# A change to a kernel

A Trainium2 kernel in raw Bass. Each change is traced through the code before it is run; then its result is given, and at the end why.

## The inputs

From the reference program:

~~~python
D_MODEL = 1024
BATCH = 1
SEQ = 4096
DEPTH = 1
CHUNK = 64
N_MIXERS = 4
HEAD_DIM = 64
W_MIX = D_MODEL
N_HEADS = W_MIX // HEAD_DIM
N_KV_HEADS = 4
KV_W = N_KV_HEADS * HEAD_DIM
SWA_WINDOW = 128
SWA_PREV_CHUNKS = SWA_WINDOW // CHUNK - 1
CHUNK_PREV = 8
REL_CLIP = 128
CONV_WIDTH = 3
N_MEM = 256
MEM_HEADS = 4
MEM_HEAD_DIM = 128
MEM_W = MEM_HEADS * MEM_HEAD_DIM
BRANCH_W = W_MIX + MEM_W
DECAY_LORA = 64
ICLR_LORA = 64
RWKV_HEADS = N_HEADS
RWKV_HEAD_DIM = HEAD_DIM
GN_EPS = 64e-5
NORM_EPS = 1e-6
NEG_INF = -1e30
P_A = 3 * W_MIX
P_B = W_MIX + 2 * KV_W
P_C = 3 * W_MIX
P_D = 3 * W_MIX + DECAY_LORA + ICLR_LORA
P_MIX = (P_A, P_B, P_C, P_D)
kernel_name = 'interleaved_chunk_causal_hybrid_trunk'
_drawn_inputs = setup_inputs
def setup_inputs(seed: int = 0) -> dict:
    key = jax.random.key(seed)
    ks = jax.random.split(key, 26)
    f32 = jnp.float32
    def nrm(k, shape, scale):
        return jax.random.normal(k, shape, f32) * scale
    n_a, n_b, n_c, n_d = _n_of(0), _n_of(1), _n_of(2), _n_of(3)
    extra = BRANCH_W + MEM_W
    return {
        'x': nrm(ks[0], (BATCH, SEQ, D_MODEL), 1.0),
        'mem': nrm(ks[1], (BATCH, N_MEM, D_MODEL), 1.0),
        'pre_norm': 1.0 + nrm(ks[2], (DEPTH, D_MODEL), 0.1),
        'post_norm': 1.0 + nrm(ks[3], (DEPTH, D_MODEL), 0.1),
        'mem_norm': 1.0 + nrm(ks[4], (DEPTH, D_MODEL), 0.1),
        'w_mem_kv': nrm(ks[5], (DEPTH, D_MODEL, 2 * MEM_W), D_MODEL ** -0.5),
        'w_out': nrm(ks[6], (DEPTH, BRANCH_W, D_MODEL), BRANCH_W ** -0.5),
        'w_in_a': nrm(ks[7], (n_a, D_MODEL, P_A + extra), D_MODEL ** -0.5),
        'conv_a': nrm(ks[8], (n_a, CONV_WIDTH, W_MIX), CONV_WIDTH ** -0.5),
        'w_in_b': nrm(ks[9], (n_b, D_MODEL, P_B + extra), D_MODEL ** -0.5),
        'sinks_b': nrm(ks[10], (n_b, N_HEADS), 1.0),
        'w_in_c': nrm(ks[11], (n_c, D_MODEL, P_C + extra), D_MODEL ** -0.5),
        'relbias_c': nrm(ks[12], (n_c, N_HEADS, 2 * REL_CLIP + 1), 0.5),
        'w_in_d': nrm(ks[13], (n_d, D_MODEL, P_D + extra), D_MODEL ** -0.5),
        'mu_d': jax.random.uniform(ks[14], (n_d, P_D), f32, 0.0, 1.0),
        'w0_d': jax.random.uniform(ks[15], (n_d, W_MIX), f32, -2.0, 4.0),
        'w2_d': nrm(ks[16], (n_d, DECAY_LORA, W_MIX), DECAY_LORA ** -0.5),
        'a0_d': nrm(ks[17], (n_d, W_MIX), 0.5),
        'a2_d': nrm(ks[18], (n_d, ICLR_LORA, W_MIX), ICLR_LORA ** -0.5),
        'kk_d': 0.85 + nrm(ks[19], (n_d, W_MIX), 0.1),
        'ka_d': 1.0 + nrm(ks[20], (n_d, W_MIX), 0.1),
        'rk_d': nrm(ks[21], (n_d, W_MIX), 0.1),
        'lnw_d': 1.0 + nrm(ks[22], (n_d, W_MIX), 0.1),
        'lnb_d': nrm(ks[23], (n_d, W_MIX), 0.02),
    }
def setup_inputs(seed=0):
    import zlib
    import numpy as np
    out = dict(_drawn_inputs(seed))
    spreads = {}
    factors = {'mem_norm': 7.083}
    for name, (base, spread) in spreads.items():
        noise = np.random.default_rng([zlib.crc32(name.encode()), seed]).standard_normal(out[name].shape)
        drawn = base * np.exp(spread * noise) if base else spread * noise
        out[name] = __import__('jax').numpy.asarray(drawn.astype(out[name].dtype))
    for name, factor in factors.items():
        out[name] = (out[name] * factor).astype(out[name].dtype)
    return out
~~~

## The kernel

This version passes the check below. Parts that the changes do not touch are left out, as marked.

~~~python
from contextlib import ExitStack
import concourse.bass as bass
from concourse import mybir
P = 128
D = 1024
SEQ = 4096
T = 512
NT = SEQ // T
SUB = T // P
KT = D // P
HK = KT // 2
CONV = 3
HALO = CONV - 1
MH = 4
HD = 128
NM = 256
MT = NM // P
BR = D + MH * HD
BT = BR // P
HALF = 512
EPS = 1e-6
SCALE = HD ** -0.5
MACROS = NT // 2
PAIRS = 20
PRODUCTS = 7
ALL_PAIRS = MACROS * PAIRS
UNITS0 = PAIRS * PRODUCTS
KINDS = ["m", "m"] + ["c", "u", "b", "g"] * 4 + ["q", "q"]
FIRST_C, FIRST_Q = 2, 18
LAST_ROWS = list(range(18, PAIRS)) + list(range(18))
R1, R5, R6, R3, R7, R2, R4, M0, M1 = range(PRODUCTS + 2)
SLOTS = 4
CHUNKS = 6
UNIT = 2 * HALF
X_AFTER = {2: 0, 3: 2, 4: 1, 5: 3}
OUT = MACROS
OUT_PAIRS = NT * SUB // 2
LAST_PAIR = ALL_PAIRS + OUT_PAIRS - 1
FIRST_ORDER = [R1, R5, R6, R3, R7, R2, R4, M0, M1]
OUT_ORDER = [R1, R5, R6, R3, M0, R7, R2, M1, R4]
OUT_STEPS = [(ALL_PAIRS + j, r) for j in range(OUT_PAIRS) for r in (OUT_ORDER if j else FIRST_ORDER)]
OUT_X_AT = {122: 0, 123: 1, 124: 3, 125: 2}
OUT_RAW_AT = 127
KV_BLOCKS = 2 * MH
KV_AT = [17 + 2 * b for b in range(KV_BLOCKS)]
HEADS = NT * MH
SCORE_AT = [33 + 80 * n // (HEADS - 1) for n in range(HEADS)]
TURN_AT = [s + 3 for s in SCORE_AT]
WEIGH_AT = [s + 4 for s in SCORE_AT]
UNIT_OF = {}
KV_UNIT = {}
for _p in range(ALL_PAIRS):
    for _r in range(PRODUCTS):
        UNIT_OF[_p, _r] = len(UNIT_OF) + len(KV_UNIT)
        _s = (_p - (MACROS - 1) * PAIRS) * PRODUCTS + _r
        if _s in KV_AT:
            for _h in range(2):
                KV_UNIT[KV_AT.index(_s), _h] = len(UNIT_OF) + len(KV_UNIT)
FIRST_OUT = len(UNIT_OF) + len(KV_UNIT)
for _p, _r in OUT_STEPS:
    UNIT_OF[_p, _r] = len(UNIT_OF) + len(KV_UNIT)
ALL_UNITS = len(UNIT_OF) + len(KV_UNIT)
BUILT = {u: n for n, u in enumerate(sorted([u for (p, r), u in UNIT_OF.items() if p < PAIRS or p >= ALL_PAIRS]
                                           + list(KV_UNIT.values())))}
LOADS = {}
for _u in range(ALL_UNITS):
    if _u not in BUILT:
        LOADS[_u] = sum(1 for v in LOADS if v % SLOTS == _u % SLOTS) + 1
X11, X21, X22, X12, G0, G1 = range(6)
PLACE, TIMES, WAS = {}, {}, {}
for _p in list(range(PAIRS)) + list(range(ALL_PAIRS, ALL_PAIRS + OUT_PAIRS)):
    for _x in (X11, X21, X22, X12) if _p < PAIRS else (X11, X21, X22, X12, G0, G1):
        if _p < PAIRS:
            _n = (4 * _p + _x) % CHUNKS
        elif _x in (X22, G0, G1):
            _n = (2, 4, 5)[((X22, G0, G1).index(_x) + _p) % 3]
        else:
            _n = {X11: 0, X21: 1, X12: 3}[_x]
        _before = [k for k in PLACE if PLACE[k] == _n]
        PLACE[_p, _x], TIMES[_p, _x] = _n, len(_before) + 1
        if _before:
            WAS[_p, _x] = _before[-1]
def row_of(p):
    return p % PAIRS if p < (MACROS - 1) * PAIRS else LAST_ROWS[p % PAIRS]
def kind_of(p):
    return KINDS[row_of(p)] if p < ALL_PAIRS else "y"
def count(kinds, p):
    return sum(kind_of(n) in kinds for n in range(p))
def built_pair(p):
    return p if p < PAIRS else PAIRS + p - ALL_PAIRS
def trunk(nc, x, x_t, mem, in_gains, post_g, conv, w_in, w_kv, w_conv, w_mem, out):
    f32 = mybir.dt.float32
    f32r = mybir.dt.float32r
    ALU = mybir.AluOpType
    ACT = mybir.ActivationFunctionType
    AX = mybir.AxisListType
    with ExitStack() as ctx:
        base = -(-nc.sbuf_base // 64) * 64
        KB = 1024
        def at(name, offset, shape, dt=f32):
            return nc.alloc_sbuf_tensor_at(name, [P] + list(shape), dt, offset=base + offset)
        def sem(name):
            return ctx.enter_context(nc.semaphore(name))
# ... lines 104 to 107 left out
        X_AT = 140 * KB
        x_in = at("x_in", X_AT, [2, KT, T])
        Z_AT = 172 * KB
        zb = at("zb", Z_AT, [4, HALO + T])
        M_AT = Z_AT + 4 * (HALO + T) * 4
        mix = at("mix", M_AT, [4, T])
        U_AT = M_AT + 8 * KB
# ... lines 115 to 118 left out
        Q_AT = U_AT + 8 * KB
# ... lines 120 to 122 left out
        S_AT = Q_AT + 6 * KB
        st_w = at("st_w", S_AT, [2, HALF])
        C_AT = S_AT + 4 * KB
# ... lines 126 to 130 left out
        eps = at("eps", C_AT + 1280, [1])
        rmax = at("rmax", C_AT + 1312, [SUB])
        nmax = at("nmax", C_AT + 1344, [SUB])
        rsum = at("rsum", C_AT + 1376, [SUB])
        rinv = at("rinv", C_AT + 1408, [SUB])
        ysq = at("ysq", C_AT + 1440, [2, 2])
        yms = at("yms", C_AT + 1472, [2])
# ... lines 138 to 145 left out
        k_lo = at("k_lo", X_AT + 4 * KB, [MH, NM], f32r)
        probs = at("probs", X_AT + 8 * KB, [2, SUB, NM])
        pt_hi = at("pt_hi", X_AT + 16 * KB, [MT, T], f32r)
        pt_lo = at("pt_lo", X_AT + 20 * KB, [MT, T], f32r)
# ... lines 150 to 161 left out
        XP = len(x_res)
        post_gain = at("post_gain", Q_AT + 2 * KB, [D])
        psum = ctx.enter_context(nc.psum_tensor("banks", [P, 8, HALF], f32))
        bank_a = [psum[:, 0, :], psum[:, 1, :]]
        bank_x = psum[:, 2, :]
        bank_b = psum[:, 3, :]
        token_sums = psum[:, 4, :]
        first_sums = [psum[:, 4, :], psum[:, 5, :]]
# ... lines 170 to 176 left out
        w_split = nc.dram_tensor("w_split", [UNITS0, P, UNIT], f32, kind="Internal").ap()
        mem_kept = nc.dram_tensor("mem_kept", [NT * SUB, P, MH, P], f32, kind="Internal").ap()
        q_kept = nc.dram_tensor("q_kept", [MACROS, MH, 2, P, T], f32, kind="Internal").ap()
        m_kept = nc.dram_tensor("m_kept", [MACROS, MH, 2, P, T], f32, kind="Internal").ap()
        g_kept = nc.dram_tensor("g_kept", [NT * SUB, 2, P, HK, P], f32, kind="Internal").ap()
# ... lines 182 to 212 left out
        c22_done = sem("c22_done")
        c11_done = sem("c11_done")
        copied = sem("copied")
        silu_done = sem("silu_done")
# ... lines 217 to 234 left out
        mem_kept_dma = [sem(f"mem_kept_dma{n}") for n in range(2)]
        q_dma = [sem(f"q_dma{n}") for n in range(2)]
        m_dma = [sem(f"m_dma{n}") for n in range(2)]
        q_hi_done = sem("q_hi_done")
        q_lo_done = sem("q_lo_done")
        scores_done = sem("scores_done")
        rmax_done = sem("rmax_done")
        nmax_done = sem("nmax_done")
        exp_done = sem("exp_done")
        rinv_done = sem("rinv_done")
        probs_done = sem("probs_done")
        turned_done = sem("turned_done")
        pt_hi_done = sem("pt_hi_done")
        pt_lo_done = sem("pt_lo_done")
        pv_done = sem("pv_done")
        mem_gated = sem("mem_gated")
        ysq_done = sem("ysq_done")
        ysd_done = sem("ysd_done")
        yrs_done = sem("yrs_done")
        y_scaled = sem("y_scaled")
        y_final = sem("y_final")
        x_res_dma = [sem(f"x_res_dma{n}") for n in range(XP)]
        out_dma = [sem(f"out_dma{n}") for n in range(XP)]
        block = ctx.enter_context(nc.Block())
        Y11, Y12 = x_in[:, 0, 0:HK, :], x_in[:, 1, 0:HK, :]
        Y21, Y22 = x_in[:, 0, HK:, :], x_in[:, 1, HK:, :]
        Y_OF = [Y11, Y12, Y12, Y22, Y11, Y21, Y21]
        WM_HI = [x_r[:, 0, 0:HK, :], x_r[:, 1, 0:HK, :]]
        WM_LO = [x_r[:, 0, HK:, :], x_r[:, 1, HK:, :]]
        def flat(ap):
            return ap.rearrange("p a b -> p (a b)")
        def sums_of(tile):
            return st if tile == 1 else acc
        def raw(p, x):
            return raws[:, PLACE[p, x], :]
        def raw_landed(eng, p, x):
            eng.wait_ge(raw_dma[PLACE[p, x]], 16 * TIMES[p, x])
        def raw_used(eng, p, x):
            if x in (X11, X21):
                eng.wait_ge(w_sum, sums_before(p, R7))
            else:
                eng.wait_ge(w_lo, BUILT[UNIT_OF[p, {X12: R2, X22: R4, G0: M0, G1: M1}[x]]] + 1)
        def done_with(p, r):
            if kind_of(p) != "y":
                return UNIT_OF[p, r]
            if p == ALL_PAIRS:
                return UNIT_OF[p, {R3: M0, R7: R7, R2: M0, R4: M1}[r]]
            return UNIT_OF[p, {R3: M0, R7: R7, R2: R2, R4: R4}[r]]
        def mix_free(eng, p):
            if p == ALL_PAIRS:
                eng.wait_ge(g_kept_dma, 32 * 4 * MACROS)
            else:
                eng.wait_ge(y_final, 2 * (p - ALL_PAIRS))
        def unit_source(p, r):
            if r in (R1, R2, R4, M0, M1):
                return raw(p, {R1: X11, R2: X12, R4: X22, M0: G0, M1: G1}[r])
            return st_w[:, 0, :] if r in (R5, R3) else st_w[:, 1, :]
        TEMP = {R3: u2, R7: p5, R2: s1}
        OF = {R3: 1, R7: 3, R2: 0, R4: 2}
        ORDER = {R3: 1, R7: 2, R2: 3, R4: 4}
        def temp_free(eng, p, r):
            kind = kind_of(p)
            if kind in "qcy":
                eng.wait_ge({R3: c12_done, R7: c22_done, R2: c11_done}[r], p + 1)
            elif kind == "m":
                eng.wait_ge(silu_done, 4 * count("mg", p) + ORDER[r])
            else:
                eng.wait_ge({"u": z_done, "b": b_used, "g": gated}[kind], 4 * conv_group(p) + ORDER[r])
        def sums_before(p, r):
            return 4 * built_pair(p) + min(r, 4)
        def conv_group(p):
            return (p // PAIRS) * 4 + (row_of(p) - FIRST_C) // 4
        def added_before(tile):
            return (tile - 2) * (KT - 1)
        def zb_free(eng, p):
            m = p // PAIRS
            if kind_of(p) == "q":
                if row_of(p) > FIRST_Q:
                    eng.wait_ge(q_kept_dma, 16 * (2 * m + 1))
                elif m < MACROS - 1:
                    eng.wait_ge(tap0_done, 4 * 4 * (m + 1))
                    eng.wait_ge(halo_out, 2 * 4 * (m + 1))
                else:
                    eng.wait_ge(q_kept_dma, 16 * 2 * m)
            elif row_of(p) > FIRST_C:
                eng.wait_ge(tap0_done, 4 * conv_group(p))
                eng.wait_ge(halo_out, 2 * conv_group(p))
            elif m:
                eng.wait_ge(q_kept_dma, 16 * count("q", p))
        def normed_for(m, block):
            return 2 * KT * m + (("11", "12", "22", "21") if m == 0 else ("11", "21", "12", "22")).index(block) * HK + HK
        def prefetch_steps(m):
            return (45, 55, 58), (66, 76, 79)
        @block.sync
        def _(sp):
            def load_raw(p, x):
# ... lines 331 to 334 left out
                else:
                    sub = 2 * (p - ALL_PAIRS) + (x in (X21, X22, G1))
                    if x in (G0, G1):
                        for h in range(2):
                            sp.wait_ge(mem_kept_dma[h], 16 * MH // 2 * (sub // SUB + 1))
                        src = flat(mem_kept[sub])
                    else:
                        sp.wait_ge(g_kept_dma, 32 * 4 * (sub // (2 * SUB) + 1))
                        src = flat(g_kept[sub, 1 * (x in (X22, X12))])
                sp.dma_start(raw(p, x), src).then_inc(raw_dma[PLACE[p, x]], 16)
            def load_x(n, m):
                tile, half = n % 2, n // 2
                src = x_t[2 * m + tile] if m < MACROS else w_conv[tile]
                sp.dma_start(x_in[:, tile, half * HK:(half + 1) * HK, :],
                             src[:, half * HK:(half + 1) * HK, :]).then_inc(x_dma[n], 16)
            def load_unit(u, kept):
                slot = u % SLOTS
                sp.wait_ge(unit_done, u - SLOTS + 1)
                sp.dma_start(flat(slots[:, slot, :, :].bitcast(f32)), w_split[kept]).then_inc(slot_dma[slot], 16)
# ... lines 354 to 361 left out
            for u in range(UNITS0):
# ... lines 363 to 365 left out
                sp.dma_start(w_split[u], flat(slots[:, slot, :, :].bitcast(f32))).then_inc(slot_kept[slot], 16)
                if r == R1 and p + 1 < PAIRS:
                    load_raw(p + 1, X11)
                    load_raw(p + 1, X21)
# ... lines 370 to 377 left out
            def load_kv(b):
                if b >= 2:
                    sp.wait_ge(w_lo, UNITS0 + 2 * (b - 1))
                sp.dma_start(flat(raw_kv[b % 2]), w_kv[b]).then_inc(kv_dma[b % 2], 16)
            def load_q(n):
                t, h = divmod(n, MH)
                if n >= 2:
                    sp.wait_ge(q_lo_done, n - 1)
                sp.wait_ge(q_kept_dma, 16 * 2 * (t // 2 + 1))
                sp.dma_start(q_raw[n % 2], q_kept[t // 2, h, t % 2]).then_inc(q_dma[n % 2], 16)
            def load_m(n):
                t, h = divmod(n, MH)
                if n >= 2:
                    sp.wait_ge(mem_gated, n - 1)
                else:
                    sp.wait_ge(w_lo, UNITS0 + 2 * KV_BLOCKS)
                sp.wait_ge(m_kept_dma, 16 * 2 * (t // 2 + 1))
                sp.dma_start(m_raw[n % 2], m_kept[t // 2, h, t % 2]).then_inc(m_dma[n % 2], 16)
            for m in range(1, MACROS):
                for i in range(PAIRS):
                    p = m * PAIRS + i
                    for r in range(PRODUCTS):
                        step = i * PRODUCTS + r
                        load_unit(UNIT_OF[p, r], row_of(p) * PRODUCTS + r)
                        if m + 1 < MACROS:
                            continue
# ... lines 404 to 440 left out
        def _(pool):
# ... lines 442 to 450 left out
            def kept_as(kept, m, f):
                return kept[m, 2 * f:2 * f + 2].rearrange("f t p n -> p (f t) n")
            def keep(p):
                m, i, kind = p // PAIRS, row_of(p), kind_of(p)
                if kind == "q":
                    pool.wait_ge(c12_done, p + 1)
                    pool.wait_ge(c22_done, p + 1)
                    pool.wait_ge(c11_done, p + 1)
                    pool.wait_ge(copied, count("qcy", p) + 1)
                    pool.dma_start(kept_as(q_kept, m, i - FIRST_Q), zb[:, :, HALO:]).then_inc(q_kept_dma, 16)
# ... lines 461 to 463 left out
                if kind == "g":
                    group = (i - FIRST_C) // 4
                    pool.wait_ge(gated, 4 * (count("g", p) + 1))
                    for f in range(2):
                        pool.dma_start(g_kept[2 * SUB * m:2 * SUB * (m + 1), group // 2, :, group % 2 * 2 + f, :].rearrange("s p n -> p s n"),
                                       flat(mix[:, 2 * f:2 * f + 2, :]).rearrange("p (s n) -> p s n", n=P)).then_inc(g_kept_dma, 16)
            def keep_gated(n):
                t, h = divmod(n, MH)
                pool.wait_ge(mem_gated, n + 1)
                pool.dma_start(mem_kept[t * SUB:(t + 1) * SUB, :, h, :].rearrange("s p n -> p s n"),
                               gated_mem[:, n % 2, :].rearrange("p (s n) -> p s n", n=P)).then_inc(mem_kept_dma[n % 2], 16)
            for p in range((MACROS - 1) * PAIRS):
                keep(p)
            for step in range(PAIRS * PRODUCTS):
                p, r = divmod(step, PRODUCTS)
                if r == R5 and p:
                    keep((MACROS - 1) * PAIRS + p - 1)
                for n in range(HEADS):
# ... lines 482 to 484 left out
            def load_residual(n):
                if n >= XP:
                    pool.wait_ge(out_dma[n % XP], 16 * (n // XP))
                pool.dma_start(x_res[n % XP], x[n * P:(n + 1) * P, :]).then_inc(x_res_dma[n % XP], 16)
# ... lines 489 to 493 left out
            load_residual(1)
            for n in range(NT * SUB):
                if n + 2 < NT * SUB:
                    load_residual(n + 2)
                pool.wait_ge(y_final, n + 1)
                pool.dma_start(out[n * P:(n + 1) * P, :], x_res[n % XP]).then_inc(out_dma[n % XP], 16)
            for n in range(XP):
                pool.wait_ge(out_dma[n], 16 * len(range(n, NT * SUB, XP)))
        @block.scalar
        def _(act):
            def first_squares(tile, k):
                act.wait_ge(x_dma[tile + 2 * (k // HK)], 16)
                nc.scalar.activation(first_sq[:, tile, k:k + 2, :], x_in[:, tile, k:k + 2, :],
                                     ACT.Square).then_inc(first_sq_done, 1)
            def square(tile, k):
                src = x_in[:, tile % 2, k, :]
                act.wait_ge(x_dma[tile % 2 + 2 * (k // HK)], 16 * (tile // 2 + 1))
                if k == 0:
                    act.wait_ge(normed, tile * KT)
                    nc.scalar.activation(sums_of(tile)[:], src, ACT.Square).then_inc(sq_done, 1)
                else:
                    if added_before(tile) + k > 2:
                        act.wait_ge(acc_done, added_before(tile) + k - 2)
                    nc.scalar.activation(sqt[:, k % 2, :], src, ACT.Square).then_inc(sq_done, 1)
            def root(tile, n=T):
                act.wait_ge(sums_done, tile + 1)
                sums = first_sums[tile] if tile < 2 else token_sums[:, 0:n]
                nc.scalar.activation(sums_of(tile)[:, 0:n], sums, ACT.Sqrt, scale=1.0 / D,
                                     bias=eps[:]).then_inc(sd_done, 1)
            def build_hi(u, src):
                slot = u % SLOTS
                if u >= SLOTS:
                    act.wait_ge(unit_done, u - SLOTS + 1)
                    if u < UNITS0:
                        act.wait_ge(slot_kept[slot], 16 * (u // SLOTS))
                nc.scalar.activation(slots[:, slot, 0, :], src, ACT.Copy).then_inc(w_hi, 1)
            def unit_hi(p, r):
                if r in (R1, R2, R4, M0, M1):
                    raw_landed(act, p, {R1: X11, R2: X12, R4: X22, M0: G0, M1: G1}[r])
                else:
                    act.wait_ge(w_sum, sums_before(p, r))
                build_hi(UNIT_OF[p, r], unit_source(p, r))
            def ahead(m, step):
                n = step + SLOTS
                if m == 0 and n < UNITS0:
                    unit_hi(n // PRODUCTS, n % PRODUCTS)
                elif m == MACROS - 1 and n >= UNITS0:
                    unit_hi(*OUT_STEPS[n - UNITS0])
                elif m == OUT and n < len(OUT_STEPS):
                    unit_hi(*OUT_STEPS[n])
            def kv_hi(b, half):
                act.wait_ge(kv_dma[b % 2], 16 * (b // 2 + 1))
                build_hi(KV_UNIT[b, half], raw_kv[b % 2][:, half, :])
            def operand_hi(m, r):
                if m:
                    act.wait_ge(unit_done, UNIT_OF[m * PAIRS - 1, r] + 1)
                if m == OUT and r in (R1, R3, R2):
                    act.wait_ge(x_dma[{R1: 0, R3: 3, R2: 2}[r]], 16 * (OUT + 1))
                elif r == R1:
                    act.wait_ge(normed, normed_for(m, "11"))
                elif r == R5:
                    act.wait_ge(t_made, 4 * m + 1)
                elif r == R6:
                    act.wait_ge(t_made, 4 * m + 2)
                elif r == R3:
# ... lines 559 to 566 left out
            def evacuate(p, r):
                m, kind, a = p // PAIRS, kind_of(p), bank_a[p % 2]
                if r in (R1, R5, R6):
                    act.wait_ge(unit_done, UNIT_OF[p, r] + 1)
                if r == R4:
                    act.wait_ge(unit_done, done_with(p, R4) + 1)
                if r == R1:
                    if p:
                        temp_free(act, p - 1, R2)
                    nc.scalar.activation(s1[:], a, ACT.Copy).then_inc(s1_done, 1)
                elif r == R5:
                    if p:
                        temp_free(act, p - 1, R7)
                    nc.scalar.activation(p5[:], bank_x, ACT.Copy).then_inc(p5_done, 1)
                elif r == R6:
                    if p:
                        temp_free(act, p - 1, R3)
# ... lines 584 to 590 left out
                if kind in "mg" and r in (R3, R7, R2, R4):
# ... lines 592 to 601 left out
                    else:
                        act.wait_ge({R3: c12_done, R7: c22_done, R2: c11_done}[r], p + 1)
                        src = TEMP[r][:]
                        dst = src if kind == "g" else mix[:, OF[r], :]
# ... lines 606 to 619 left out
            def query(n):
                act.wait_ge(q_dma[n % 2], 16 * (n // 2 + 1))
                if n:
                    act.wait_ge(scores_done, n)
                nc.scalar.activation(q_hi[:], q_raw[n % 2], ACT.Copy).then_inc(q_hi_done, 1)
            def soften(n):
                act.wait_ge(nmax_done, n + 1)
                if n >= 2:
                    act.wait_ge(turned_done, n - 1)
                for s in range(SUB):
                    nc.scalar.activation(probs[:, n % 2, s, :], scores[:, s, :], ACT.Exp, scale=SCALE, bias=nmax[:, s:s + 1],
                                         accum_out=rsum[:, s:s + 1]).then_inc(exp_done, 1)
            def turned(n):
                act.wait_ge(turned_done, n + 1)
                if n:
                    act.wait_ge(pv_done, n)
                nc.scalar.activation(flat(pt_hi[:]), flat(probs_t), ACT.Copy).then_inc(pt_hi_done, 1)
            def attention(step):
                if step == SCORE_AT[0] - 1:
                    query(0)
                for n in range(HEADS):
                    if step == TURN_AT[n] + 1:
                        turned(n)
                for n in range(HEADS):
                    if step == SCORE_AT[n] + 1:
                        if n + 1 < HEADS:
                            query(n + 1)
                        soften(n)
            def memory(p, r, step):
                if 6 <= step < 6 + KT // 2:
                    for k in (2 * (step - 6), 2 * (step - 6) + 1):
                        act.wait_ge(mem_dma, 16)
                        if k == 0:
                            act.wait_ge(normed, NT * KT)
                            nc.scalar.activation(acc[:, 0:NM], mem_in[:, k, :], ACT.Square).then_inc(sq_done, 1)
                        else:
                            if k > 2 or added_before(NT):
                                act.wait_ge(acc_done, added_before(NT) + max(k - 2, 0))
                            nc.scalar.activation(sqt[:, k % 2, 0:NM], mem_in[:, k, :], ACT.Square).then_inc(sq_done, 1)
                if step == 12:
                    root(NT, NM)
                if step == 15:
                    act.wait_ge(normed, NT * KT + KT)
                    nc.scalar.activation(mem_hi[:], mem_in[:], ACT.Copy).then_inc(mem_hi_done, 1)
                if step + 1 in KV_AT:
# ... lines 665 to 709 left out
            def norm_root(n):
# ... lines 711 to 713 left out
                if n % 2 == 0:
                    act.wait_ge(c12_done, p + 1)
                    act.wait_ge(c11_done, p + 1)
                else:
                    act.wait_ge(copied, count("qcy", p) + 1)
# ... lines 719 to 750 left out
        def _(dve):
            def add_square(tile, k, n=T):
                dve.wait_ge(sq_done, (tile - 2) * KT + k + 1)
                if k > 1:
                    dve.wait_ge(acc_done, added_before(tile) + k - 1)
                dst = sums_of(tile)[:, 0:n]
                nc.vector.tensor_tensor(dst, sqt[:, k % 2, 0:n], dst, ALU.add).then_inc(acc_done, 1)
            def inverse(tile, n=T):
                dve.wait_ge(sd_done, tile + 1)
                dst = sums_of(tile)[:, 0:n]
                nc.vector.reciprocal(dst, dst).then_inc(rs_done, 1)
            def norm(tile, k):
                dve.wait_ge(rs_done, tile + 1)
                row = x_in[:, tile % 2, k, :]
                nc.vector.scalar_tensor_tensor(out=row, in0=row, scalar=gains[:, 0, k:k + 1], in1=sums_of(tile)[:],
                                               op0=ALU.mult, op1=ALU.mult).then_inc(normed, 1)
            def token_sum(m, n):
# ... lines 768 to 774 left out
                elif n == 1:
                    if m < OUT:
                        dve.wait_ge(normed, normed_for(m, "22"))
                    else:
                        dve.wait_ge(x_dma[3], 16 * (OUT + 1))
                    dve.wait_ge(hop_lo_done, m * PRODUCTS + R5 + 1)
                    dst, a, b = Y12, Y22, Y12
                elif n == 2:
# ... lines 783 to 788 left out
            def operand_lo(m, r):
                dve.wait_ge(hop_hi_done, m * PRODUCTS + r + 1)
                nc.vector.tensor_tensor(hop_lo[:, r, :, :], Y_OF[r], hop_hi[:, r, :, :].bitcast(f32),
                                        ALU.subtract).then_inc(hop_lo_done, 1)
            def weight_sum(p, r):
                if r == R5:
                    raw_landed(dve, p, X21)
                    raw_landed(dve, p, X22)
                    if p:
                        dve.wait_ge(w_lo, BUILT[UNIT_OF[PAIRS - 1 if p == ALL_PAIRS else p - 1, R3]] + 1)
                    args = st_w[:, 0, :], raw(p, X21), raw(p, X22), ALU.add
                elif r == R6:
                    raw_landed(dve, p, X11)
                    dve.wait_ge(w_sum, sums_before(p, R5))
                    args = st_w[:, 1, :], st_w[:, 0, :], raw(p, X11), ALU.subtract
                elif r == R3:
                    raw_landed(dve, p, X12)
                    dve.wait_ge(w_lo, BUILT[UNIT_OF[p, R5]] + 1)
                    dve.wait_ge(w_sum, sums_before(p, R6))
                    args = st_w[:, 0, :], raw(p, X12), st_w[:, 1, :], ALU.subtract
                else:
                    dve.wait_ge(w_lo, BUILT[UNIT_OF[p, R6]] + 1)
                    args = st_w[:, 1, :], raw(p, X11), raw(p, X21), ALU.subtract
                nc.vector.tensor_tensor(*args).then_inc(w_sum, 1)
            def split_lo(u, src):
                dve.wait_ge(w_hi, BUILT[u] + 1)
                slot = u % SLOTS
                nc.vector.tensor_tensor(slots[:, slot, 1, :], src, slots[:, slot, 0, :].bitcast(f32),
                                        ALU.subtract).then_inc(w_lo, 1)
            def build(p, r):
                if r + 1 in (R5, R6, R3, R7):
                    weight_sum(p, r + 1)
                split_lo(UNIT_OF[p, r], unit_source(p, r))
            def ahead(m, step):
                n = step + SLOTS
                if m == 0 and n < UNITS0:
                    build(n // PRODUCTS, n % PRODUCTS)
                elif m == MACROS - 1 and n >= UNITS0:
                    build(*OUT_STEPS[n - UNITS0])
                elif m == OUT and n < len(OUT_STEPS):
                    build(*OUT_STEPS[n])
            def kv_lo(b, half):
                split_lo(KV_UNIT[b, half], raw_kv[b % 2][:, half, :])
            def keys_values(b):
                dve.wait_ge(kv_hi_done, b + 1)
                if b < MH:
                    nc.vector.tensor_tensor(k_lo[:, b, :], kv_out, k_hi[:, b, :].bitcast(f32),
                                            ALU.subtract).then_inc(kv_lo_done, 1)
                else:
                    cols = slice((b - MH) * HD, (b - MH + 1) * HD)
                    nc.vector.tensor_tensor(v_lo[:, :, cols], v_turned.rearrange("p (a d) -> p a d", a=MT),
                                            v_hi[:, :, cols].bitcast(f32), ALU.subtract).then_inc(kv_lo_done, 1)
            def add(p, r):
                kind = kind_of(p)
                dve.wait_ge(unit_done, done_with(p, r) + 1)
                if r == R3:
                    dve.wait_ge(u2_done, p + 1)
                    src, done = bank_x, c12_done
                elif r == R7:
                    dve.wait_ge(p5_done, p + 1)
                    src, done = bank_a[p % 2], c22_done
                else:
                    dve.wait_ge(s1_done, p + 1)
                    src, done = bank_b, c11_done
                dst = TEMP[r][:]
                if kind in "qc":
# ... lines 855 to 862 left out
            def use(p, r):
# ... lines 864 to 868 left out
                else:
                    dve.wait_ge(unit_done, UNIT_OF[p, R4] + 1)
                    src = bank_a[p % 2]
                if kind == "g":
                    dve.wait_ge(silu_done, 4 * count("mg", p) + ORDER[r])
                    dve.wait_ge(b_used, 4 * group + ORDER[r])
                elif r != R4:
                    dve.wait_ge({R3: c12_done, R7: c22_done, R2: c11_done}[r], p + 1)
                if kind == "u":
                    dst, done = zb[:, n, HALO:], z_done
# ... lines 879 to 916 left out
            def query(n):
                dve.wait_ge(q_hi_done, n + 1)
                nc.vector.tensor_tensor(q_lo[:], q_raw[n % 2], q_hi[:].bitcast(f32), ALU.subtract).then_inc(q_lo_done, 1)
            def row_maxima(n):
                dve.wait_ge(scores_done, n + 1)
                if n:
                    dve.wait_ge(exp_done, n * SUB)
                nc.vector.tensor_reduce(rmax[:], scores, AX.X, ALU.max).then_inc(rmax_done, 1)
                dve.wait_ge(rmax_done, n + 1)
                nc.vector.tensor_scalar(nmax[:], rmax[:], -SCALE, None, ALU.mult).then_inc(nmax_done, 1)
            def soften(n):
                dve.wait_ge(exp_done, (n + 1) * SUB)
                nc.vector.reciprocal(rinv[:], rsum[:]).then_inc(rinv_done, 1)
                dve.wait_ge(rinv_done, n + 1)
                for s in range(SUB):
                    row = probs[:, n % 2, s, :]
                    nc.vector.tensor_scalar(row, row, rinv[:, s:s + 1], None, ALU.mult).then_inc(probs_done, 1)
            def turned(n):
                dve.wait_ge(pt_hi_done, n + 1)
                nc.vector.tensor_tensor(flat(pt_lo[:]), flat(probs_t), flat(pt_hi[:]).bitcast(f32),
                                        ALU.subtract).then_inc(pt_lo_done, 1)
            def gate(n):
                dve.wait_ge(pv_done, n + 1)
                dve.wait_ge(m_dma[n % 2], 16 * (n // 2 + 1))
                if n >= 2:
                    dve.wait_ge(mem_kept_dma[n % 2], 16 * (n // 2))
                nc.vector.tensor_tensor(gated_mem[:, n % 2, :], mem_o, m_raw[n % 2], ALU.mult).then_inc(mem_gated, 1)
# ... lines 944 to 959 left out
            def memory(p, r, step):
                if 7 <= step < 7 + KT // 2:
                    for k in (2 * (step - 7), 2 * (step - 7) + 1):
                        if k == 0:
                            continue
                        dve.wait_ge(sq_done, (NT - 2) * KT + k + 1)
                        if k > 1:
                            dve.wait_ge(acc_done, added_before(NT) + k - 1)
                        nc.vector.tensor_tensor(acc[:, 0:NM], sqt[:, k % 2, 0:NM], acc[:, 0:NM],
                                                ALU.add).then_inc(acc_done, 1)
                if step == 12:
                    inverse(NT, NM)
                if 13 <= step < 15:
                    dve.wait_ge(rs_done, NT + 1)
                    for k in range(HK * (step - 13), HK * (step - 13) + HK):
                        row = mem_in[:, k, :]
# ... lines 976 to 998 left out
            inverse(1)
            operand_lo(0, R1)
            for k in range(HK):
                norm(1, k)
            token_sum(0, 0)
            build(0, 1)
            for k in range(HK, KT):
                norm(1, k)
            operand_lo(0, R5)
            token_sum(0, 1)
            build(0, 2)
            token_sum(0, 2)
            operand_lo(0, R6)
            build(0, 3)
            operand_lo(0, R3)
            for p in range(ALL_PAIRS):
                m, i = divmod(p, PAIRS)
                kind = kind_of(p)
                for r in range(PRODUCTS):
# ... lines 1018 to 1024 left out
                    if r in (R3, R7, R2):
                        add(p, r)
                    if r == R1 and p and kind_of(p - 1) == "g":
                        use(p - 1, R4)
                    if kind in "ub":
# ... lines 1030 to 1033 left out
                    if kind == "u" and r == R4:
                        convolve(p, 0)
                    if kind == "b" and r in (R1, R5, R6):
                        convolve(p, r - R1 + 1)
                    if m == 0 and step in (R5, R3, R2):
                        operand_lo(0, {R5: R7, R3: R2, R2: R4}[r])
                    if m == 0 and step == R6:
                        for k in range(HK, KT):
                            norm(0, k)
# ... lines 1043 to 1045 left out
                    if i == PAIRS - 1:
                        if r in (R5, R6, R7, R2, R4):
                            operand_lo(m + 1, {R5: R1, R6: R5, R7: R6, R2: R3, R4: R7}[r])
                        if r in (R6, R3):
                            token_sum(m + 1, {R6: 1, R3: 2}[r])
                    if m and step == R1:
                        operand_lo(m, R2)
                        token_sum(m, 3)
                    if m and step == R5:
                        operand_lo(m, R4)
                    if m + 1 < MACROS:
# ... lines 1057 to 1065 left out
                            token_sum(m + 1, 0)
                    elif step == 130:
                        token_sum(OUT, 0)
                    if m + 1 == MACROS:
                        memory(p, r, step)
            def finish(n):
                one = slice(n % 2, n % 2 + 1)
                y, row = flat(mix[:, n % 2 * 2:n % 2 * 2 + 2, :]), x_res[n % XP]
                dve.wait_ge(ysd_done, n + 1)
                nc.vector.reciprocal(yrs[:, one], ysd[:, one]).then_inc(yrs_done, 1)
                dve.wait_ge(yrs_done, n + 1)
                if n == 0:
                    dve.wait_ge(post_dma, 16)
                nc.vector.scalar_tensor_tensor(out=y, in0=y, scalar=yrs[:, one], in1=post_gain[:],
                                               op0=ALU.mult, op1=ALU.mult).then_inc(y_scaled, 1)
                dve.wait_ge(x_res_dma[n % XP], 16 * (n // XP + 1))
                dve.wait_ge(y_scaled, n + 1)
                nc.vector.tensor_tensor(row, y, row, ALU.add).then_inc(y_final, 1)
            for n, (p, r) in enumerate(OUT_STEPS):
                j = p - ALL_PAIRS
                if n == 0:
                    use(ALL_PAIRS - 1, R4)
                if n and OUT_STEPS[n - 1][1] == M1:
                    finish(2 * (OUT_STEPS[n - 1][0] - ALL_PAIRS))
                if r == R5 and j:
                    finish(2 * j - 1)
                for output in (R3, R7, R2):
                    if UNIT_OF[p, r] == done_with(p, output):
                        add(p, output)
                if r == M1:
                    dve.wait_ge(unit_done, UNIT_OF[p, M1] + 1)
                    dve.wait_ge(c22_done, p + 1)
                    nc.vector.tensor_tensor(mix[:, 3, :], bank_m[p % 2], mix[:, 3, :], ALU.add).then_inc(c22_full, 1)
                if n == 0:
                    operand_lo(OUT, R2)
                    token_sum(OUT, 3)
                if n == 1:
                    operand_lo(OUT, R4)
                ahead(OUT, n)
                if n in (3, 4):
                    half = n - 3
                    dve.wait_ge(w_mem_hi, half + 1)
                    dve.wait_ge(hop_lo_done, (OUT + 1) * PRODUCTS)
                    nc.vector.tensor_tensor(WM_LO[half], (w_raw[:], Y22)[half], WM_HI[half].bitcast(f32),
                                            ALU.subtract).then_inc(w_mem_lo, 1)
            finish(NT * SUB - 1)
        @block.tensor
        def _(pe):
            def product(dst, left, right, first, last):
                (a, b), (c, d) = left, right
                nc.tensor.matmul(dst, a, c, start=first, stop=False, skip_group_check=True)
                nc.tensor.matmul(dst, a, d, start=False, stop=False, skip_group_check=True)
                return nc.tensor.matmul(dst, b, c, start=False, stop=last, skip_group_check=True)
            def sum_first(tile):
                pe.wait_ge(first_added, (tile + 1) * HK)
                nc.tensor.matmul(first_sums[tile], ones[:], first_sq[:, tile, 0, :], start=True,
                                 stop=True).then_inc(sums_done, 1)
            def sum_tokens(tile, n=T):
                pe.wait_ge(acc_done, added_before(tile + 1))
                pe.wait_ge(sd_done, tile)
                nc.tensor.matmul(token_sums[:, 0:n], ones[:], sums_of(tile)[:, 0:n], start=True,
                                 stop=True).then_inc(sums_done, 1)
            def unit(u):
                return slots[:, u % SLOTS, 0, :], slots[:, u % SLOTS, 1, :]
            def unit_ready(u):
                if u in BUILT:
                    pe.wait_ge(w_lo, BUILT[u] + 1)
                else:
                    pe.wait_ge(slot_dma[u % SLOTS], 16 * LOADS[u])
            def bank_read(p):
                kind = kind_of(p)
                if kind in "qcy":
                    pe.wait_ge(copied, count("qcy", p) + 1)
                elif kind in "mg":
                    pe.wait_ge(silu_done, 4 * (count("mg", p) + 1))
                else:
                    pe.wait_ge(z_done if kind == "u" else b_used, 4 * (conv_group(p) + 1))
            def multiply(p, r):
                m, i = divmod(p, PAIRS)
                if p > ALL_PAIRS:
                    i = p
                dst = {R5: bank_x, R3: bank_x, R2: bank_b}.get(r, bank_a[p % 2])
                u = UNIT_OF[p, r]
                unit_ready(u)
                if i == 0:
                    pe.wait_ge(hop_lo_done, m * PRODUCTS + r + 1)
                if r == R1 and p >= 2:
                    bank_read(p - 2)
                elif r == R5 and p:
                    pe.wait_ge(c12_done, p)
                elif r == R6:
                    pe.wait_ge(s1_done, p + 1)
                elif r == R3:
                    pe.wait_ge(p5_done, p + 1)
                elif r == R7:
                    pe.wait_ge(u2_done, p + 1)
                elif r == R2 and p:
                    pe.wait_ge(c11_done, p)
                elif r == R4:
                    pe.wait_ge(c22_done, p + 1)
                starts = (R1, R5) if p > ALL_PAIRS else (R1, R5, R2)
                for k in range(HK):
                    w = [a[:, k * P:(k + 1) * P] for a in unit(u)]
                    op = product(dst, w, [a[:, r, k, :] for a in (hop_hi, hop_lo)], k == 0 and r in starts, k == HK - 1)
                op.then_inc(unit_done, 1)
            def keys_values(b):
                if b == 0:
                    pe.wait_ge(mem_lo_done, 1)
                elif b <= MH:
                    pe.wait_ge(kv_lo_done, b)
                else:
                    pe.wait_ge(v_copied, b - MH)
                for half in range(2):
                    u = KV_UNIT[b, half]
                    unit_ready(u)
                    for k in range(HK):
                        w = [a[:, k * P:(k + 1) * P] for a in unit(u)]
                        kk = half * HK + k
                        op = product(kv_out, w, [a[:, kk, :] for a in (mem_hi, mem_lo)], kk == 0, kk == KT - 1)
                    op.then_inc(unit_done, 1)
            def turn_values(b):
                pe.wait_ge(v_copied, b - MH + 1)
                if b > MH:
                    pe.wait_ge(kv_lo_done, b)
                for a in range(MT):
                    op = nc.tensor.transpose(v_turned[:, a * HD:(a + 1) * HD], v_t[:, a * P:(a + 1) * P], ident[:])
                op.then_inc(v_turned_done, 1)
            def score(n):
                h = n % MH
                pe.wait_ge(q_lo_done, n + 1)
                if n:
                    pe.wait_ge(exp_done, n * SUB)
                else:
                    pe.wait_ge(kv_lo_done, KV_BLOCKS)
                keys = [a[:, h, :] for a in (k_hi, k_lo)]
                for s in range(SUB):
                    op = product(scores[:, s, :], [a[:, s * P:(s + 1) * P] for a in (q_hi, q_lo)], keys, True, True)
                op.then_inc(scores_done, 1)
            def turn(n):
                pe.wait_ge(probs_done, (n + 1) * SUB)
                if n:
                    pe.wait_ge(mem_gated, n)
                for s in range(SUB):
                    for a in range(MT):
                        op = nc.tensor.transpose(probs_t[:, a, s * P:(s + 1) * P], probs[:, n % 2, s, a * P:(a + 1) * P], ident[:])
                op.then_inc(turned_done, 1)
            def weigh(n):
                h = n % MH
                pe.wait_ge(pt_lo_done, n + 1)
                for a in range(MT):
                    values = [u[:, a, h * HD:(h + 1) * HD] for u in (v_hi, v_lo)]
                    op = product(mem_o, values, [u[:, a, :] for u in (pt_hi, pt_lo)], a == 0, a == MT - 1)
                op.then_inc(pv_done, 1)
            def add_memory(p, r):
                unit_ready(UNIT_OF[p, r])
                first = p == ALL_PAIRS
                if r == M0:
                    outputs = [(1, bank_x, False), (0, bank_b, not first)]
                    pe.wait_ge(c11_done, p)
                else:
                    outputs = [(1, bank_m[p % 2], True), (0, bank_a[p % 2], False)]
                    if first:
                        pe.wait_ge(exp_done, HEADS * SUB)
                    if p - ALL_PAIRS >= 2:
                        pe.wait_ge(c22_full, p - ALL_PAIRS - 1)
                for half, dst, start in outputs:
                    if r == M1 and half == 0:
                        pe.wait_ge(c22_done, p + 1)
                    if first and r == M0:
                        pe.wait_ge(w_mem_lo, half + 1)
                    for k in range(MH):
                        g = [a[:, k * P:(k + 1) * P] for a in unit(UNIT_OF[p, r])]
                        w = [a[:, k, :] for a in (WM_HI[half], WM_LO[half])]
                        op = product(dst, g, w, start and k == 0, k == MH - 1)
                op.then_inc(unit_done, 1)
            pe.wait_ge(consts_set, 5)
            sum_first(0)
            sum_first(1)
            for p in range(ALL_PAIRS):
                m, i = divmod(p, PAIRS)
                for r in range(PRODUCTS):
                    step = i * PRODUCTS + r
                    multiply(p, r)
                    if m + 1 < MACROS:
                        for half, (squares, sums, norms) in enumerate(prefetch_steps(m)):
                            if step == sums:
                                sum_tokens(2 * (m + 1) + half)
                    else:
                        if step == 11:
                            sum_tokens(NT, NM)
                        if step - 1 in KV_AT and KV_AT.index(step - 1) >= MH:
                            turn_values(KV_AT.index(step - 1))
                        if step in KV_AT:
                            keys_values(KV_AT.index(step))
                        for n in range(HEADS):
                            if step == TURN_AT[n]:
                                turn(n)
                            if step == SCORE_AT[n]:
                                score(n)
                        for n in range(HEADS):
                            if step == WEIGH_AT[n]:
                                weigh(n)
            for n, (p, r) in enumerate(OUT_STEPS):
                if r in (M0, M1):
                    add_memory(p, r)
                else:
                    multiply(p, r)
def kernel(**inputs):
# ... lines 1274 to 1280 left out
    def columns(w, col):
        return w[:, col:col + P].reshape(2, HK, P, P).transpose(2, 0, 1, 3).reshape(P, 2, HALF)
    def pair(col):
        first, second = columns(w_in, col), columns(w_in, col + P)
        return np.stack([first[:, 0], second[:, 0], second[:, 1], first[:, 1]])
    cols = [gate_col + D, gate_col + D + 2 * P]
    for j in range(0, KT, 2):
        cols += [c + j * P for c in (c_col, u_col, b_col, gate_col)]
    cols += [q_col, q_col + 2 * P]
    ins = {
        "x": np.asarray(inputs["x"])[0],
        "x_t": np.asarray(inputs["x"])[0].reshape(NT, T, KT, P).transpose(0, 3, 2, 1),
        "mem": np.asarray(inputs["mem"])[0].reshape(NM, KT, P).transpose(2, 1, 0),
        "in_gains": np.stack([np.asarray(inputs[g])[0].reshape(KT, P).T for g in ("pre_norm", "mem_norm")], axis=1),
# ... lines 1295 to 1300 left out
    }
    nc = bacc.Bacc("TRN2", target_bir_lowering=False, num_devices=1)
    arrays, args = {}, []
    for name, a in ins.items():
        arrays[f"in_{name}"] = np.ascontiguousarray(a)
        args.append(nc.dram_tensor(f"in_{name}", list(a.shape), mybir.dt.from_np(a.dtype), kind="ExternalInput").ap())
    out = nc.dram_tensor("out_x", [SEQ, D], mybir.dt.float32, kind="ExternalOutput").ap()
    trunk(nc, *args, out)
    r = run_bass_kernel_spmd(nc, [arrays], core_ids=[0])
    return np.asarray(r.results[0]["out_x"]).reshape(1, SEQ, D)
~~~

## The check

Each version is built for the chip and then run in the instruction-level simulator with its race detector on. The run must end, and the outputs must be finite and agree with the reference within bounds. A version can fail by a data race, a semaphore race, a deadlock, NaN or inf, wrong values, a read of memory that it has not written, or a refusal by the build. The simulator fills memory that was never written with NaN and refuses most reads of bytes that still belong to an earlier tile.

## Change 1, to the kernel above

~~~diff
--- before.py
+++ after.py
@@ -36,9 +36,8 @@
 OUT = MACROS
 OUT_PAIRS = NT * SUB // 2
 LAST_PAIR = ALL_PAIRS + OUT_PAIRS - 1
-FIRST_ORDER = [R1, R5, R6, R3, R7, R2, R4, M0, M1]
-OUT_ORDER = [R1, R5, R6, R3, M0, R7, R2, M1, R4]
-OUT_STEPS = [(ALL_PAIRS + j, r) for j in range(OUT_PAIRS) for r in (OUT_ORDER if j else FIRST_ORDER)]
+OUT_ORDER = [R1, R5, R6, R3, R7, R2, R4, M0, M1]
+OUT_STEPS = [(ALL_PAIRS + j, r) for j in range(OUT_PAIRS) for r in OUT_ORDER]
 OUT_X_AT = {122: 0, 123: 1, 124: 3, 125: 2}
 OUT_RAW_AT = 127
 KV_BLOCKS = 2 * MH
@@ -277,9 +276,7 @@
         def done_with(p, r):
             if kind_of(p) != "y":
                 return UNIT_OF[p, r]
-            if p == ALL_PAIRS:
-                return UNIT_OF[p, {R3: M0, R7: R7, R2: M0, R4: M1}[r]]
-            return UNIT_OF[p, {R3: M0, R7: R7, R2: R2, R4: R4}[r]]
+            return UNIT_OF[p, {R3: M0, R7: R7, R2: M0, R4: M1}[r]]
         def mix_free(eng, p):
             if p == ALL_PAIRS:
                 eng.wait_ge(g_kept_dma, 32 * 4 * MACROS)
@@ -1163,7 +1160,7 @@
                     pe.wait_ge(c11_done, p)
                 elif r == R4:
                     pe.wait_ge(c22_done, p + 1)
-                starts = (R1, R5) if p > ALL_PAIRS else (R1, R5, R2)
+                starts = (R1, R5, R2)
                 for k in range(HK):
                     w = [a[:, k * P:(k + 1) * P] for a in unit(u)]
                     op = product(dst, w, [a[:, r, k, :] for a in (hop_hi, hop_lo)], k == 0 and r in starts, k == HK - 1)
@@ -1220,8 +1217,7 @@
                 unit_ready(UNIT_OF[p, r])
                 first = p == ALL_PAIRS
                 if r == M0:
-                    outputs = [(1, bank_x, False), (0, bank_b, not first)]
-                    pe.wait_ge(c11_done, p)
+                    outputs = [(1, bank_x, False), (0, bank_b, False)]
                 else:
                     outputs = [(1, bank_m[p % 2], True), (0, bank_a[p % 2], False)]
                     if first:
~~~

### Trace

1. Hunks in order.
 - Hunk 1: drops `FIRST_ORDER`. All 16 output pairs take R1, R5, R6, R3, R7, R2, R4, M0, M1. This touches `OUT_STEPS`, `UNIT_OF`, `BUILT`, slot indices and every loop over `OUT_STEPS`.
 - Hunk 2: `done_with` for kind "y" always gives R3→M0, R7→R7, R2→M0, R4→M1. This touches waits on `unit_done`.
 - Hunk 3: in `multiply`, R2 gets `start=True` on bank_b for every pair.
 - Hunk 4: in `add_memory`, M0 on bank_b never starts, and `pe.wait_ge(c11_done, p)` is removed.

2. Unit numbering. `UNIT_OF[_p, _r]` is filled over `OUT_STEPS`, and PE, ACT and DVE use the same list, so slot `u % SLOTS` and `BUILT[u]` still follow issue order. `FIRST_OUT` does not move. The step count is 16*9 = 144, as before. The `build` chain (R1 brings R5's sum, R5 brings R6's, R6 brings R3's, R3 brings R7's) relies on R1, R5, R6, R3, R7 coming in sequence, and they do.

3. Hunks 3 and 4, bank_b. Does M0 of p > ALL_PAIRS write bank_b while DVE still reads pair p-1's c11? PE now issues R2(p) before M0(p), and R2 has `elif r == R2 and p: pe.wait_ge(c11_done, p)`. That wait stands ahead of both writers of the bank, so the removed one was covered. R2 with `start=True` clears the bits and overwrites; M0 half 0 then adds. As the Trainium skill says of PSUM, `first_mm` clears the bank's bits in the written quadrants, and later matmuls without it accumulate. M0 is in the same bank and opens no second group there. Closed.

4. bank_x. R5(p) starts after `c12_done >= p`. R3 waits `p5_done`, and then M0 half 1 adds with start False. DVE's `add(p, R3)` waits `done_with` = M0's unit, so it reads the full sum. R5(p+1) then waits `c12_done >= p+1`, which that add supplies. Closed by the R5 wait.

5. bank_a[p%2]. R1 starts it; R6, R7, R4 and M1 half 0 accumulate. `add(p, R7)` reads it after R7, and R4 waits `c22_done >= p+1` before writing. M1 half 0 follows with the same wait. ACT's evacuation of R4 waits `done_with(p, R4)` = M1's unit, the last writer. R1(p+2) waits `bank_read(p)`, which is `copied`. For bank_m, M1(p) waits `c22_full >= p-ALL_PAIRS-1` from the third pair on, unchanged. No read falls in the middle of a write here.

6. Temporaries, a middle pair j=7. DVE at step R7 does `add(p, R7)`; at step M0 the loop `for output in (R3, R7, R2)` does R3 and then R2. At M1 it adds bank_m to `mix[:, 3, :]`. ACT's R1 of pair 8 waits `c11_done`, its R5 `c22_done` and its R6 `c12_done`, all issued by DVE in pair 7. PE needs nothing of pair 8 to finish pair 7, so no cycle forms. The inner bodies of `add` and `evacuate` are partly left out and are not guessed at.

7. Raw slots. X22(p+1) takes G0(p)'s place, since indices 0+(p+1) and 1+p agree modulo 3. `raw_used` therefore waits for M0(p)'s `w_lo`. M0(p) is built before R1(p+1), whose build first needs X22(p+1). G0(p+1) replaces G1(p), also built earlier, and G1(p+1) replaces X22(p), freed by R4(p). The printed waits contain no cycle; the sync loop's own order is left out.

8. DVE's `finish` calls under the new list. The triggers are `if n and OUT_STEPS[n - 1][1] == M1: finish(2 * (OUT_STEPS[n - 1][0] - ALL_PAIRS))` and `if r == R5 and j: finish(2 * j - 1)`, with `finish(NT * SUB - 1)` after the loop.
 - n=8 is M1 of j=0. At n=9 (R1, j=1) the previous step is M1, giving finish(0). At n=10 (R5, j=1) comes finish(1).
 - Middle, j=7: M1 is n=71. At n=72 comes finish(14), and at n=73, j=8, finish(15).
 - Pair j=14 ends at n=134. At n=135 comes finish(28), and at n=136 finish(29).
 - Pair j=15 runs n=135..143, with M1 at n=143, the last step. finish(30) would need an iteration n=144 whose predecessor is M1.

9. Does any line make up for finish(30)? `enumerate(OUT_STEPS)` stops at 143. The only call after the loop is `finish(NT * SUB - 1)` = finish(31). Before the change, OUT_ORDER ended M1, R4, so the R4 iteration saw M1 behind it and called finish(30). Now no call has argument 30. The suspicion stands.

10. Following it. The calls 0..29 give `yrs_done` 30 increments, one each. finish(31) first waits `ysd_done >= 32`. ACT's loop around `norm_root` is left out, so whether 32 arrives there is open; if it does not, DVE stops at this wait. If it does, the reciprocal raises `yrs_done` to 31, and the next line is `dve.wait_ge(yrs_done, n + 1)` with n=31, which asks for 32. Its only printed producer is `finish`, and DVE itself is blocked. Either way DVE never proceeds.

11. Consequence on the other queue: `y_final` stays at 30. Pool at n=30 waits `pool.wait_ge(y_final, n + 1)`, that is 31, which never comes, so rows 30 and 31 are never stored and the block cannot end.

12. Could something fail earlier? `mix_free` for the last pair asks `y_final >= 2*15 = 30`; finish(29), at n=136, precedes `add(p, R7)` at n=139, so it is satisfied. Residual slots are reloaded only after `out_dma`. Steps 3 to 7 show no unordered access in the printed lines.

13. Weighing. The PSUM part of the reordering holds, the removed `c11_done` wait being covered by R2's. The missing finish(30) is certain on every schedule: DVE waits for a count that it alone can raise. The forecast is a hang at the tail, before any comparison of values can be made.

Verdict before the run: it deadlocks (chance of passing: 3 in 100).

### Result

The version deadlocked.

~~~text
DeadlockException: Deadlock detected!
simulate(): machine quiescent with 6 timeline(s) still parked — deadlock:
  Core 0: DVE is stuck at I-9979 (TensorScalarPtr, kernel.py:1076): yrs_done (Sem190) is 31 and must be >= 32. Everything found on this core that adds to it has run; DVE I-9977 (Reciprocal, kernel.py:1072) is the last in program order.
  Core 0: PL is stuck at I-2252 (DMACopy, kernel.py:496): y_final (Sem192) is 30 and must be >= 31. DVE I-9982 (TensorTensor, kernel.py:1080) would add 1, but comes 2 instructions after I-9979, where DVE is stuck.
  Core 0: ACT is stuck at I-21511 (EventSemaphore, just after kernel.py:724): barrier_Pool_Activation_PE_DVE_SP_release (Sem97) is 0 and must be >= 1. PL I-21520 (EventSemaphore) would add 4, but comes 6 instructions after I-2252, where PL is stuck.
  Core 0: SP is stuck at I-21517 (EventSemaphore, just after kernel.py:341): barrier_Pool_Activation_PE_DVE_SP_release (Sem97) is 0 and must be >= 1. PL I-21520 (EventSemaphore) would add 4, but comes 6 instructions after I-2252, where PL is stuck.
  Core 0: PE is stuck at I-21513 (EventSemaphore, just after kernel.py:1115): barrier_Pool_Activation_PE_DVE_SP_release (Sem97) is 0 and must be >= 1. PL I-21520 (EventSemaphore) would add 4, but comes 6 instructions after I-2252, where PL is stuck.
~~~

## Trying a fix

Steps 9 to 11 found it: without `finish(30)`, `yrs_done` reads 31 where DVE needs 32, and `y_final` stays at 30 where Pool needs 31. The other three queues wait at the end barrier. The tail must call `finish(30)` before `finish(31)`.

~~~diff
--- before.py
+++ after.py
@@ -1106,4 +1106,5 @@
                     nc.vector.tensor_tensor(WM_LO[half], (w_raw[:], Y22)[half], WM_HI[half].bitcast(f32),
                                             ALU.subtract).then_inc(w_mem_lo, 1)
+            finish(NT * SUB - 2)
             finish(NT * SUB - 1)
         @block.tensor
~~~

All 32 calls of `finish` now run in order, so `yrs_done` and `y_final` reach 32 and Pool can store both last rows. ACT is parked only at the end barrier, so it is likely that `norm_root` gave all 32 roots. The remaining risk is wrong values, which the deadlock hid, or an unordered access in the last two rows. The new order copies the first pair's, which favours a pass. Chance of passing: 90 in 100.

The patched version passed the check.

The run confirms that calling block 30's `finish` before the last one lets the kernel end with values within bounds (the patched version was not run on a chip). The patch cures the fault and keeps every hunk of the change; a call at the end of the loop's body, in its last step only, would issue the same instructions. The forecast's "likely" about `norm_root` rests on left-out lines, but the failing run had shown it: the reciprocal ran behind the `ysd_done` wait.

## Why change 1 failed

The rule comes from the code: the wait for `yrs_done` at `n + 1` counts the calls of `finish` up to and including its own, so all 32 calls must be made, in order. Before the change a step always followed M1: `FIRST_ORDER` ended with M1 but pair 1 came after it, and `OUT_ORDER` ended `M1, R4`. A chip would likely hang as well (not run): the Trainium skill's page on debugging hangs names unsatisfiable semaphore waits as a usual cause.

The trace in hindsight. Steps 8 to 11 decided it, and their call schedule and counts hold when recounted: pair j covers n=9j to 9j+8, so j=7 ends at 71, j=14 at 134 and j=15 at 143. The rows 30 and 31 of step 11, like the last two rows in the forecast of the fix, are blocks of 128 rows each, `out[n * P:(n + 1) * P, :]`.

Step 10 left open whether `ysd_done` reaches 32, since ACT's loop around `norm_root` is not printed. The failing run settles it: I-9977 ran, so that wait was met. Steps 6 and 7 set aside the left-out bodies of `add` and `evacuate` and SP's own order; the hang came only at the tail, and the patched version passes with those lines unchanged. Step 3's cover for the removed `c11_done` wait follows from R2's printed wait, and the patched version passes without the removed one.

To carry over. When a loop's step order is changed and an action is triggered by the previous step's kind, check whether that kind now ends the list, and count the calls against the waits that are numbered by call.
